# A change to a kernel

A Trainium2 kernel in Tile for eight cores. Each change is traced through the code before it is run; then its result is given, and at the end why.

## The inputs

From the reference program:

~~~python
D_MODEL = 1024
BATCH = 1
SEQ = 512
DEPTH = 2
CTX_LEN = 256
GRID_W = 64
N_MIXERS = 3
N_MOD = 9
MACARON_WEIGHT = 0.5
D_FF = 256 * ((8 * D_MODEL // 3 + 255) // 256)
NORM_EPS = 1e-6
ROPE_THETA = 10000.0
Q_BLOCK = 128
DA_HEAD_DIM = 64
DA_HEADS = D_MODEL // (2 * DA_HEAD_DIM)
DA_WIDTH = DA_HEADS * 2 * DA_HEAD_DIM
HG_KEY = 128
HG_VAL = 128
HG_HEADS = D_MODEL // HG_VAL
HG_KW = HG_HEADS * HG_KEY
HG_VW = HG_HEADS * HG_VAL
HG_CHUNK = 64
GQA_HEAD_DIM = 128
GQA_Q_HEADS = D_MODEL // GQA_HEAD_DIM
GQA_KV_HEADS = GQA_Q_HEADS // 4
GQA_GROUP = GQA_Q_HEADS // GQA_KV_HEADS
GQA_Q_W = GQA_Q_HEADS * GQA_HEAD_DIM
GQA_KV_W = GQA_KV_HEADS * GQA_HEAD_DIM
N_DA = (DEPTH + N_MIXERS - 1) // N_MIXERS
N_HG = (DEPTH + N_MIXERS - 2) // N_MIXERS
N_GQA = (DEPTH + N_MIXERS - 3) // N_MIXERS
kernel_name = "hybrid_interleaved_dit_block"
_drawn_inputs = setup_float32
def setup_float32(seed: int = 0) -> dict:
    key = jax.random.key(0)
    ks = jax.random.split(key, 24)
    def nrm(k, shape, scale):
        return scale * jax.random.normal(k, shape, jnp.float32)
    def gain(k, shape):
        return 1.0 + 0.02 * jax.random.normal(k, shape, jnp.float32)
    return {
        "x": nrm(ks[0], (BATCH, SEQ, D_MODEL), 1.0),
        "c": nrm(ks[1], (BATCH, D_MODEL), 1.0),
        "ctx": nrm(ks[2], (BATCH, CTX_LEN, D_MODEL), 1.0),
        "c_ctx": nrm(ks[3], (D_MODEL,), 1.0),
        "w_mod": nrm(ks[4], (DEPTH, D_MODEL, N_MOD * D_MODEL), 0.5 * D_MODEL ** -0.5),
        "b_mod": nrm(ks[5], (DEPTH, N_MOD * D_MODEL), 0.01),
        "norm_g": gain(ks[6], (DEPTH, 6, D_MODEL)),
        "ffn_w_in": nrm(ks[7], (DEPTH, 2, D_MODEL, 2 * D_FF), D_MODEL ** -0.5),
        "ffn_w_out": nrm(ks[8], (DEPTH, 2, D_FF, D_MODEL), D_FF ** -0.5),
        "da_w_qkv": nrm(ks[9], (N_DA, D_MODEL, 3 * DA_WIDTH), D_MODEL ** -0.5),
        "da_lambda": nrm(ks[10], (N_DA, 4, DA_HEAD_DIM), 0.1),
        "da_subln": gain(ks[11], (N_DA, 2 * DA_HEAD_DIM)),
        "da_w_o": nrm(ks[12], (N_DA, DA_WIDTH, D_MODEL), DA_WIDTH ** -0.5),
        "hg_w_in": nrm(ks[13], (N_HG, D_MODEL, 3 * HG_KW + 2 * HG_VW), D_MODEL ** -0.5),
        "hg_lower_bound": nrm(ks[14], (2, DEPTH, HG_KW), 0.5),
        "hg_norm": gain(ks[15], (N_HG, HG_VAL)),
        "hg_w_o": nrm(ks[16], (N_HG, HG_VW, D_MODEL), HG_VW ** -0.5),
        "gqa_w_qkv": nrm(ks[17], (N_GQA, D_MODEL, GQA_Q_W + 2 * GQA_KV_W), D_MODEL ** -0.5),
        "gqa_q_norm": gain(ks[18], (N_GQA, GQA_HEAD_DIM)),
        "gqa_k_norm": gain(ks[19], (N_GQA, GQA_HEAD_DIM)),
        "gqa_w_o": nrm(ks[20], (N_GQA, GQA_Q_W, D_MODEL), GQA_Q_W ** -0.5),
    }
def setup_float32(seed=0):
    import zlib
    import numpy as np
    out = dict(_drawn_inputs(seed))
    spreads = {}
    factors = {'norm_g': 3.425, 'da_subln': 7.79, 'hg_lower_bound': 5.276, 'hg_norm': 8.0}
    for name, (base, spread) in spreads.items():
        noise = np.random.default_rng([zlib.crc32(name.encode()), seed]).standard_normal(out[name].shape)
        drawn = base * np.exp(spread * noise) if base else spread * noise
        out[name] = jnp.asarray(drawn.astype(out[name].dtype))
    for name, factor in factors.items():
        out[name] = (out[name] * factor).astype(out[name].dtype)
    return out
def setup_inputs():
    return {k: jnp.asarray(v).astype(jnp.bfloat16) for k, v in setup_float32(0).items()}
~~~

## The kernel

This version passes the check below. Parts that the changes do not touch are left out, as marked.

~~~python
import contextlib
import math
import numpy as np
import ml_dtypes
import concourse.bass as bass
from concourse import mybir
BF = mybir.dt.bfloat16
F32 = mybir.dt.float32
HF = mybir.dt.float16
AF = mybir.ActivationFunctionType
OP = mybir.AluOpType
AX = mybir.AxisListType
GROUPS = [list(range(8))]
EPS = 1e-6
D = 1024
FF = 2816
FS = 352
FT = (128, 128, 96)
# ... lines 19 to 24 stand in the diff
    return {
        "ctx": (None, AXES, None),
        "ffn_w_out": (None, None, AXES, None),
# ... lines 28 to 31 left out
def _const_bf16():
# ... lines 33 to 37 left out
    ones_d = np.full((128, 128), 1.0 / D)
# ... lines 39 to 43 left out
    while b < 128:
        same = (s // (2 * b)) == (t // (2 * b))
        diff = ((s // b) % 2) != ((t // b) % 2)
        masks.append(same & diff)
        b *= 2
    cols = [ident, perm, ones_d, ones_h] + [m.astype(np.float64) for m in masks]
    return np.concatenate(cols, axis=1).astype(ml_dtypes.bfloat16)
# ... lines 51 to 61 left out
class Plan:
    LAT = {"P": 0.10, "A": 0.12, "V": 0.10, "G": 0.12, "S": 0.0, "D": 0.0}
    def __init__(self):
        self.free = {e: 0.0 for e in self.LAT}
        self.live = []
# ... lines 67 to 72 stand in the diff
        self.live.append(th)
        self._next(th, None)
        return th[5]
    def fire(self, name, t):
        self.events[name] = t
# ... lines 78 to 81 left out
    def _next(self, th, val):
        try:
            th[3] = th[2].send(val)
            while th[3][0] == "prio":
                th[0] = th[3][1]
                th[3] = th[2].send(None)
        except StopIteration as e:
            th[3] = None
            th[5]["done"] = e.value if e.value is not None else 0.0
            th[4] = "end"
    def run(self):
        while True:
# ... lines 94 to 97 left out
            while moved:
                moved = False
                for th in list(self.live):
                    if th[4] == "end":
                        continue
                    r = th[3]
                    if r[0] == "wait" and r[1] in self.events:
                        self._next(th, self.events[r[1]])
                        moved = True
                    elif r[0] == "join" and r[1]["done"] is not None:
                        self._next(th, r[1]["done"])
                        moved = True
            best = None
            for th in self.live:
                if th[4] == "end":
                    continue
                r = th[3]
                if r[0] == "op":
                    key = (max(self.free[r[1]], r[3]), th[0], r[3])
                elif r[0] == "get":
# ... lines 118 to 120 left out
                    key = (max(sorted(p.values())[r[3] - 1], r[2]), th[0], r[2])
                else:
                    continue
                if best is None or key < best[0]:
                    best = (key, th)
            if best is None:
                live = [t for t in self.live if t[4] != "end"]
                if not live:
                    return
# ... lines 130 to 135 stand in the diff
                self.free[e] = start + r[2]
                self._next(th, start + r[2] + self.LAT[e])
            else:
                p = self.pools[r[1]]
                got = sorted(p, key=lambda k: (max(p[k], start), k))[:r[3]]
                self._next(th, [(i, p.pop(i)) for i in got])
def op(e, cost, *deps):
    return ("op", e, cost, max(deps) if deps else 0.0)
def P(cost, *deps):
    return op("P", cost, *deps)
def A(cost, *deps):
    return op("A", cost, *deps)
def V(cost, *deps):
    return op("V", cost, *deps)
def G(cost, *deps):
    return op("G", cost, *deps)
MC = 0.1313
class K:
# ... lines 154 to 161 left out
    def after(self, inst, dep, why="pace"):
# ... lines 163 to 180 left out
    def banks(self, n, dt=F32, t=0.0):
        got = yield ("get", "ps", t, n)
# ... lines 183 to 186 left out
    def slot(self, shape, dt, name, t=0.0):
        ((i, tr),) = yield ("get", "z", t, 1)
        return i, self.z.tile(shape, dt, name=name, tag=f"z{i}"), tr
    def zfree(self, i, t):
# ... lines 191 to 201 stand in the diff
            with tc.collective(replica_groups=GROUPS, shared_outs=[dst], sems=1, stream=stream) as cc:
                (r,) = cc.sems
                with self.queued():
# ... lines 205 to 211 stand in the diff
        def emit():
            if self.sent is not None:
                tc.hold_ready_signals(GROUPS, self.sent, stream=stream)
            with tc.collective(replica_groups=GROUPS, shared_outs=[dst], shared_ins=[src], sems=1, stream=stream) as cc:
                (r,) = cc.sems
                with self.queued():
# ... lines 218 to 224 stand in the diff
        c = 0.115 + n * 0.00072
        t = yield A(c, t)
        nc.scalar.activation(e, in_, AF.Exp, scale=-1.0)
        t = yield A(c, t)
        nc.scalar.activation(e, e, AF.Ln, bias=1.0)
        t = yield A(c, t)
        nc.scalar.activation(out, e, AF.Exp, scale=-1.0)
        return t
# ... lines 233 to 239 stand in the diff
        nc.scalar.activation(r, ps[:, 0:n], AF.Ln, bias=self.eps[:])
        self.bfree(b, t)
# ... lines 242 to 244 left out
    def stat_x(self, src, c, t):
        nc, tk = self.nc, TK[c]
# ... lines 247 to 252 left out
    def vc(self, c):
        return 0.065 + TK[c] * 8 / 960
    def mul_u(self, src, vec, c, t):
        u = self.w.tile([128, 8, TK[c]], F32, name="u", tag="u" + c, bufs=2)
        t = yield V(self.vc(c), t)
        self.nc.vector.tensor_mul(u[:], src, self.bc(vec, TK[c]))
        self.uu[c] = u
# ... lines 260 to 265 stand in the diff
            r, tr = yield from self.stat_x(x[:], c, t)
            u = self.w.tile([128, 8, tk], F32, name="u", tag="u" + c, bufs=2)
            tu = yield V(self.vc(c), tr)
            nc.vector.tensor_mul(u[:], x[:], self.bcm(r[:], 8))
            tv = yield ("wait", vecname[0])
            Av, Sv = self.vecs[vecname[1]][:, self.cond[c], :], self.vecs[vecname[2]][:, self.cond[c], :]
            t = yield V(self.vc(c), tu, tv)
            nc.vector.tensor_mul(u[:], u[:], self.bc(Av, tk))
        else:
            tv = yield ("wait", vecname[0])
            Av, Sv = self.vecs[vecname[1]][:, self.cond[c], :], self.vecs[vecname[2]][:, self.cond[c], :]
            hu = self.plan.spawn(self.mul_u(x[:], Av, c, max(t, tv)), self.PG)
# ... lines 278 to 283 left out
        t = yield V(self.vc(c), t)
        nc.vector.tensor_add(h[:], u[:], self.bc(Sv, tk))
# ... lines 286 to 294 stand in the diff
        gg = self.vecs[vec][:, self.cond[c], :]
        hu = self.plan.spawn(self.mul_u(y, gg, c, max(t, tv)), self.PG)
# ... lines 297 to 304 left out
    def copy(self, eng, out, in_):
        if eng == "A":
            self.nc.scalar.copy(out, in_)
        else:
            self.nc.vector.tensor_copy(out, in_)
    def out_bank(self, c, g, part, terms, t, fin):
        nc, n = self.nc, 8 * TK[c]
        nd = 512 // n
        b, py, tb = yield from self.bank(t=t)
        for j in range(nd):
# ... lines 315 to 321 stand in the diff
        i_ = py[:].rearrange("p (d s t) -> p d s t", d=nd, s=8)
        if g % 2 == 0:
            t = yield A(0.478, t)
            self.nc.scalar.copy(o, i_)
        else:
            t = yield V(0.598, t)
            self.nc.vector.tensor_copy(o, i_)
        self.bfree(b, t)
        return t
    def out_proj(self, c, terms, t):
        tk = TK[c]
        part = self.w.tile([128, 8, 8, tk], BF, name="part", tag="part" + c)
        fin = []
        for g in range(tk // 8):
            yield from self.out_bank(c, g, part, terms, t, fin)
        for f in fin:
# ... lines 338 to 341 left out
        t = yield from self.reducescatter(red[:], part[:].rearrange("p s d t -> p s (d t)"), c, t)
        return t
    def proj(self, c, ps, lhs, t, tb):
        nc, tk, hall = self.nc, TK[c], self.hall[c]
        for q in range(2):
            te = yield P(4 * 8 * tk / 1950, t, tb)
# ... lines 348 to 350 left out
        return te
    def gate_act(self, pg, sg, e, t):
        t = yield from self.sigmoid(sg, pg, e, t, 384)
        t = yield V(0.465, t)
        self.nc.vector.tensor_mul(sg, sg, pg)
        return t
    def ffn_in_small(self, c, win, hid, t, tw):
# ... lines 358 to 360 left out
        for gu in range(2):
            b, pg, tb = yield from self.bank(t=t)
            banks.append((b, pg))
            for ft in range(3):
                f0 = gu * FS + ft * 128
                tp = yield from self.proj(c, pg[:, ft * 128:ft * 128 + 128], lambda kt: win[:, kt, f0:f0 + 128], t, tb)
# ... lines 367 to 373 stand in the diff
        self.bfree(banks[0][0], tg)
        self.bfree(banks[1][0], t)
# ... lines 376 to 378 left out
    def swiglu(self, b, pg, sz, hid, t):
        nc = self.nc
        z, s, tz = yield from self.slot([128, 512], F32, "sg", t)
        sg, e = s[0:sz, 0:256], s[0:sz, 256:512]
        t = yield from self.sigmoid(sg, pg[0:sz, 0:256], e, max(t, tz), 256)
        t = yield V(0.335, t)
        nc.vector.tensor_mul(sg, sg, pg[0:sz, 0:256])
        t = yield V(0.335, t)
        nc.vector.tensor_mul(hid, sg, pg[0:sz, 256:512])
        self.bfree(b, t)
        self.zfree(z, t)
        return t
    def ffn_in(self, c, win, hid, t, tw):
        hs = []
        for ft, sz in enumerate(FT):
            b, pg, tb = yield from self.bank(t=t)
            for gu in range(2):
# ... lines 396 to 402 stand in the diff
        return t
    def ffn(self, c, key, t):
        tw = yield ("wait", "win" + key)
        win = self.W["win" + key]
        hid = self.w.tile([128, 3, 8 * TK[c]], BF, name="hid", tag="hid" + c)
        if c == "c":
            t = yield from self.ffn_in(c, win, hid, t, tw)
        else:
            t = yield from self.ffn_in_small(c, win, hid, t, tw)
        self.plan.fire("in" + key + c, t)
        tw = yield ("wait", "wout" + key)
        wout = self.W["wout" + key]
        terms = []
        for ft, sz in enumerate(FT):
            terms.append((lambda dt, ft=ft, sz=sz: wout[0:sz, ft, dt * 128:dt * 128 + 128], hid[0:sz, ft, :]))
        t = yield from self.out_proj(c, terms, max(t, tw))
        self.plan.fire("out" + key + c, t)
        return t
    def piece(self, out, in_, nbytes, depth=2):
        t = self.wt[-depth] if len(self.wt) >= depth else 0.0
        t = yield op("D", nbytes / 345e3, t)
# ... lines 424 to 426 left out
        self.wq.append(d)
        self.wt.append(t + 2.2)
        return t + 2.2
    def load_win(self, key, depth=2):
# ... lines 431 to 433 left out
        yield G(0.2)
# ... lines 435 to 441 left out
        self.plan.fire("win" + key, t)
    def load_wout(self, key, depth=2):
        i, j = int(key[0]), int(key[1])
        wo = self.ins["ffn_w_out"][i, j]
        wout = self.w.tile([128, 3, D], BF, name="wout" + key, tag="wout", bufs=2)
# ... lines 447 to 449 left out
        self.plan.fire("wout" + key, t)
    def load_cols(self, name, src, blocks, depth=2):
# ... lines 452 to 457 left out
        self.plan.fire(name, tt)
    def load_mod(self, layer, t0, ntile, depth=2):
        name = f"wm{layer}_{t0}"
        wm = self.w.tile([128, 8, ntile * 128], BF, name=name, tag="wm" if ntile > 2 else "wm0")
        src = self.ins["w_mod"][layer].rearrange("(k p) f -> p k f", p=128)
        nq = 2 if ntile == 2 else 4
        k = 8 // nq
        for q in range(nq):
            t = yield from self.piece(wm[:, q * k:q * k + k, :],
                                      src[:, q * k:q * k + k, bass.ds(self.pid * (ntile * 128) + t0 * 128, ntile * 128)],
                                      ntile * 128 * 128 * k * 2, depth)
        self.W[name] = wm
        self.plan.fire(name, t)
    def weights(self):
# ... lines 472 to 483 left out
        self.plan.fire("rope", t)
        wo0 = w.tile([128, D], BF, name="wo0", tag="wo")
        t = yield from self.piece(wo0[:], ins["da_w_o"][0], 262144)
        self.W["wo0"] = wo0
        self.plan.fire("wo0", t)
        yield from self.load_win("01", 1)
        yield from self.load_wout("01", 1)
        yield ("wait", "mod0b")
        yield from self.load_mod(1, 0, 9, 1)
        for c in "c" + LAT:
            yield ("wait", "out00" + c)
        yield from self.load_win("10", 1)
        yield from self.load_wout("10", 1)
        for c in "c" + LAT:
            yield ("wait", "qkv" + c)
        yield from self.load_cols("whg", ins["hg_w_in"][0], (1, 2, 3, 0, 4), 1)
        for c in "c" + LAT:
            yield ("wait", "da" + c)
        wo1 = w.tile([128, D], BF, name="wo1", tag="wo")
        t = yield from self.piece(wo1[:], ins["hg_w_o"][0], 262144)
        self.W["wo1"] = wo1
        self.plan.fire("wo1", t)
        for c in "c" + LAT:
            yield ("wait", "out01" + c)
        yield from self.load_win("11", 1)
        yield from self.load_wout("11", 1)
    def mod_part(self, layer, t0, ntile, t):
        nc = self.nc
        name = f"wm{layer}_{t0}"
        tw = yield ("wait", name)
        wm = self.W[name]
        b, ps, tb = yield from self.bank(t=max(t, tw))
        for j in range(ntile):
            te = yield P(0.3, t, tw, tb)
# ... lines 518 to 520 left out
        mine = self.w.tile([128, 2 * ntile], F32, name=f"mmine{layer}_{t0}")
        t = yield V(0.09, te)
        nc.vector.tensor_copy(mine[:], ps[:, 0:2 * ntile])
        self.bfree(b, t)
        al = self.w.tile([128, 8, 2 * ntile], F32, name=f"mall{layer}_{t0}")
        t = yield from self.allgather(al[:], mine[:], "m", t, 0.3)
        m = self.w.tile([128, 8 * ntile, 2], F32, name=f"m{layer}_{t0}")
        nt = 8 * ntile
        t = yield V(0.07 + 2 * nt * 0.00104, t)
        nc.vector.tensor_add(m[:], al[:].rearrange("p r (j c) -> p (r j) c", c=2),
                             self.bc(self.bT[:, layer * 72 + t0:layer * 72 + t0 + nt], 2))
        return m, t
    def modvec(self, eng, kind, m, off, layer, gi, name, t):
        nc = self.nc
        a = self.w.tile([128, 2, 8], F32, name=name)
        src = m[:, off:off + 8, :].rearrange("p k c -> p c k")
        g = self.gT[:, (layer * 6 + gi) * 8:(layer * 6 + gi) * 8 + 8]
        t = yield V(0.09, t)
        if kind == "s":
            nc.vector.tensor_copy(a[:], src)
        elif kind == "a":
            nc.vector.scalar_tensor_tensor(a[:], src, 1.0, self.bcm(g, 2), OP.add, OP.mult)
        else:
            nc.vector.scalar_tensor_tensor(a[:], src, kind, self.bcm(g, 2), OP.mult, OP.mult)
        self.vecs[name] = a
        return t
# ... lines 547 to 553 stand in the diff
        o = lambda k: k * 8 - 16
        for k, kind, gi, name in ((2, 0.5, 1, "g00"), (4, "a", 2, "a0m"), (3, "s", 0, "s0m"), (5, 1.0, 3, "g0m"),
# ... lines 556 to 562 stand in the diff
                                  (3, "s", 0, "s1m"), (5, 1.0, 3, "g1m"), (7, "a", 4, "a11"), (6, "s", 0, "s11"),
                                  (8, 0.5, 5, "g11")):
            t = yield from self.modvec("v", kind, m, k * 8, 1, gi, name, t)
        self.plan.fire("mod1", t)
    def transpose_rows(self, rows, n, out, t):
        b, ps, tb = yield from self.bank(BF, t)
        t = yield P(0.1, t, tb)
# ... lines 570 to 574 left out
    def start_cond(self):
# ... lines 576 to 585 left out
        self.plan.fire("scT", t)
    def start_x(self):
        nc, w = self.nc, self.w
        b, xp, tb = yield from self.bank(BF, 4.5)
        t = yield P(0.6, 4.5)
        for k in range(8):
            nc.tensor.transpose(xp[:, k * 96:k * 96 + 96], self.xrow[0:96, k * 128:k * 128 + 128], self.ident[0:96, 0:96])
        for c, o in (("c", 0), ("a", 32), ("b", 48), ("d", 64), ("e", 80)):
            tk = TK[c]
# ... lines 595 to 597 left out
            self.plan.fire("x" + c, t)
# ... lines 599 to 603 left out
    def start_rows(self):
        nc, ins, w = self.nc, self.ins, self.w
        self.grow = w.tile([96, 128], BF, name="grow")
        yield from self.row_dma(2.5, self.grow[:], ins["norm_g"].rearrange("i j (k p) -> (i j k) p", p=128))
        self.brow = w.tile([72, 2, 128], BF, name="brow")
        yield from self.row_dma(4.5, self.brow[:], ins["b_mod"].rearrange("i (k p) -> k i p", p=128))
        self.plan.spawn(self.late_rows(), 2)
        self.bT = w.tile([128, 144], F32, name="bT")
# ... lines 612 to 617 stand in the diff
        yield from self.row_dma(11.0, self.srow[0:4, :], ins["hg_lower_bound"].rearrange("a b p -> (a b) p"))
        yield from self.row_dma(11.0, self.srow[4:5, :], ins["hg_norm"][:, :])
        yield from self.row_dma(11.0, self.srow[5:6, :], ins["da_subln"][:, :])
        self.lp = w.tile([128, 4, 64], BF, name="lp")
        yield from self.row_dma(11.0, self.lp[:], ins["da_lambda"][0].partition_broadcast(128))
        t = yield from self.transpose_rows(self.brow[:, 1, :], 72, self.bT[:, 72:144], 16.0)
        self.sT = w.tile([128, 6], F32, name="sT")
        t = yield from self.transpose_rows(self.srow, 6, self.sT[:], 16.0)
        yield from self.lam(t)
        self.plan.fire("rows", t)
        yield from self.hg_init(t)
    def body(self):
        tc, nc, ins, w = self.tc, self.nc, self.ins, self.w
        plan = self.plan
# ... lines 632 to 634 left out
        self.wq, self.wt, self.W = [], [], {}
        self.x, self.hall, self.red, self.vecs, self.uu = {}, {}, {}, {}, {}
        self.cond = {"c": 1, "a": 0, "b": 0, "d": 0, "e": 0}
        self.V0 = ("mod0", "a00", "s00")
        self.PG, self.PO = 0, 1
# ... lines 640 to 661 left out
        plan.spawn(self.weights(), 9)
        plan.spawn(self.start_cond(), 0)
        plan.spawn(self.start_x(), 1)
        plan.spawn(self.start_rows(), 2)
        plan.spawn(self.modulation(), 1.5)
        self.qT = w.tile([128, 768], HF, name="qT")
        self.kT = w.tile([128, 768], HF, name="kT")
        self.vN = w.tile([128, 6, 128], BF, name="vN")
        self.hgs, self.qg = {}, {}
# ... lines 671 to 677 stand in the diff
        t = yield ("wait", "x" + c)
        t = yield from self.pre_norm(c, self.V0, t)
        t = yield from self.ffn(c, "00", t)
        t = yield from self.post(c, "mod0b", "g00", t)
        t = yield from self.pre_norm(c, ("mod0b", "a0m", "s0m"), t)
        t = yield from self.da_qkv(c, n, t)
        o, t = yield from self.da_attend(c, n, t)
        tw = yield ("wait", "wo0")
        wo = self.W["wo0"]
        t = yield from self.out_proj(c, [(lambda dt: wo[:, dt * 128:dt * 128 + 128], o)], max(t, tw))
        plan.fire("da" + c, t)
        t = yield from self.post(c, "mod0b", "g0m", t)
        t = yield from self.pre_norm(c, ("mod0b", "a01", "s01"), t)
        t = yield from self.ffn(c, "01", t)
        t = yield from self.post(c, "mod0b", "g01", t)
        t = yield from self.pre_norm(c, ("mod1", "a10", "s10"), t)
        t = yield from self.ffn(c, "10", t)
        t = yield from self.post(c, "mod1", "g10", t)
        t = yield from self.pre_norm(c, ("mod1", "a1m", "s1m"), t)
        if c == "c":
            yield from self.hg_ctx(t)
            return
        o, t = yield from self.hg_lat(c, n - 1, t)
        tw = yield ("wait", "wo1")
        wo = self.W["wo1"]
        t = yield from self.out_proj(c, [(lambda dt: wo[:, dt * 128:dt * 128 + 128], o)], max(t, tw))
        t = yield from self.post(c, "mod1", "g1m", t)
        t = yield from self.pre_norm(c, ("mod1", "a11", "s11"), t)
        t = yield from self.ffn(c, "11", t)
        t = yield from self.post(c, "mod1", "g11", t)
        yield from self.finish(c, n - 1, t)
    def finish(self, c, n, t):
        nc, w, tk = self.nc, self.w, TK[c]
# ... lines 711 to 713 left out
        b, ps, tb = yield from self.bank(BF, t)
        t = yield P(0.6, t, tb)
        for k in range(8):
            nc.tensor.transpose(ps[0:tk, k * 128:k * 128 + 128], xb[:, k * tk:k * tk + tk], self.ident)
        z, ob, tz = yield from self.slot([tk, 1024], BF, "ob", t)
        t1 = yield V(0.6, t, tz)
        nc.vector.tensor_copy(ob[:, 0:512], ps[0:tk, 0:512])
        t = yield A(0.5, t)
        nc.scalar.copy(ob[:, 512:1024], ps[0:tk, 512:1024])
        fin = w.tile([tk, 8, 1024], BF, name="fin", tag="wm" if n % 2 == 0 else "win", bufs=1 if n % 2 == 0 else 2)
        t = yield from self.allgather(fin[:], ob[:], c, max(t, t1), 0.0456 * tk)
        nc.sync.dma_start(out=self.outs[0][0, n * 128:n * 128 + 128, :].rearrange("(r t) d -> t r d", t=tk), in_=fin[:])
# ... lines 726 to 745 left out
    def vnat(self, src, nt, outs, t, b):
        nc = self.nc
        z, vT, tz = yield from self.slot([128, 128 * nt], BF, "vT", t)
        t = yield A(0.12 + nt * 0.072, t, tz)
        nc.scalar.copy(vT[:], src)
        if b is not None:
            self.bfree(b, t)
        b, tp, tb = yield from self.bank(BF, t)
        t = yield P(0.07 * nt, t, tb)
        for tt in range(nt):
            nc.tensor.transpose(tp[:, tt * 128:tt * 128 + 128], vT[:, tt * 128:tt * 128 + 128], self.ident)
        self.zfree(z, t)
        t = yield V(0.065 + nt * 0.133, t)
        nc.vector.tensor_copy(outs, tp[:, 0:128 * nt].rearrange("p (a b) -> p a b", a=nt))
        self.bfree(b, t)
        return t
    def vproj(self, c, wt, col, outs, t):
        n = 8 * TK[c]
        b, ps, tb = yield from self.bank(t=t)
        t = yield from self.proj(c, ps[:, 0:n], lambda kt: wt[:, kt, col * 128:col * 128 + 128], t, tb)
        t = yield from self.vnat(ps[:, 0:n], n // 128, outs, t, b)
        return t
    def projs(self, c, wt, cols, t):
        n = 8 * TK[c]
        b, ps, tb = yield from self.bank(t=t)
        for i, col in enumerate(cols):
            t2 = yield from self.proj(c, ps[:, i * n:i * n + n], lambda kt: wt[:, kt, col * 128:col * 128 + 128], t, tb)
        return b, ps, t2
    def da_qkv(self, c, n, t):
        nc = self.nc
        tw = yield ("wait", "wqkv")
        wt = self.W["wqkv"]
        t = max(t, tw)
# ... lines 779 to 792 stand in the diff
            tq = yield A(0.21, tq)
            nc.scalar.copy(raw[:, 128:256], ps[:, 128:256])
            self.bfree(b, tq)
            tr = yield ("wait", "rope")
# ... lines 797 to 801 left out
            tg = yield G(0.6, tq, tz1, tr)
            nc.gpsimd.tensor_mul(t1[:], raw[:].rearrange("p (a b) -> p a b", a=2), self.bcm(C, 2))
            b, pr, tb = yield from self.bank(t=tq)
            tq = yield P(0.14, tq, tb)
            nc.tensor.matmul(pr[:, 0:256], self.perm, raw[:], start=True, stop=True)
            self.zfree(z, max(tq, tg))
            z2, t2, tz2 = yield from self.slot([128, 2, 128], F32, "rt2", tq)
            tq = yield V(0.335, tq, tr, tz2)
# ... lines 810 to 812 left out
            yield V(0.2, tq, tg)
            nc.vector.tensor_add(self.kT[:, o:o + 128], t1[:, 1, :], t2[:, 1, :])
            tq = yield V(0.2, tq, tg)
# ... lines 816 to 818 left out
        tv = yield ("join", hv)
        tq = max(tq, tv)
        self.plan.fire("qkv" + c, tq)
        return tq
    def da_attend(self, c, n, t):
        nc = self.nc
        yield ("wait", "rows")
        if c != "c":
            for s in "c" + LAT:
                ts = yield ("wait", "qkv" + s)
# ... lines 829 to 831 left out
            b, oT, tb = self.oab
            oT = oT[:, (n - 1) * 128:n * 128]
            q0 = 128 + n * 128
        else:
# ... lines 836 to 842 stand in the diff
            t = max(t, th)
        z, sq, tz = yield from self.slot([128, m], BF, "osq", t)
        zr, r, tz2 = yield from self.slot([128, m], F32, "ro", t)
        ts = yield A(0.12 + m * 0.0006, t, tz)
        nc.scalar.activation(sq[:], oT[:, 0:m], AF.Square)
# ... lines 848 to 851 left out
        nc.vector.scalar_tensor_tensor(o[:], oT[:, 0:m], self.sub[:], r[:], OP.mult, OP.mult)
# ... lines 853 to 860 left out
    def da_half(self, m, q0, half, nh, t, out):
        nc, w = self.nc, self.w
        lo, hi = 64 * m, 64 * m + 64
        key = f"{q0}_{m}"
        neg = w.tile([128, 2], F32, name="neg" + key)
        sps = []
        got = yield from self.banks(nh, t=t)
        for b, ps, tb in got:
            h = len(sps)
            tp = yield P(half / 1950, t, tb)
            nc.tensor.matmul(ps[:, 0:half], self.qT[lo:hi, q0:q0 + 128],
                             self.kT[lo:hi, h * half:(h + 1) * half], start=True, stop=True)
            tm = yield V(0.065 + half / 960, tp)
            nc.vector.tensor_reduce(neg[:, h:h + 1], ps[:, 0:half], AX.X, OP.max, negate=True)
            sps.append((b, ps))
        if nh == 2:
            ng = w.tile([128, 1], F32, name="ng" + key)
            tm = yield V(0.07, tm)
            nc.vector.tensor_tensor(ng[:], neg[:, 0:1], neg[:, 1:2], OP.min)
            ng = ng[:]
        else:
            ng = neg[:, 0:1]
        z, p, tz = yield from self.slot([128, 768], BF, "p", tm)
        l = w.tile([128, 2], F32, name="l" + key)
        for h in range(nh):
            te = yield A(0.13 + half * 0.00072, tm, tz)
            b, ps = sps[h]
            nc.scalar.activation(p[:, h * half:(h + 1) * half], ps[:, 0:half], AF.Exp, bias=ng, accum_out=l[:, h:h + 1])
            self.bfree(b, te)
        r = w.tile([128, 1], F32, name="r" + key)
        if nh == 2:
            te = yield V(0.07, te)
            nc.vector.tensor_add(r[:], l[:, 0:1], l[:, 1:2])
            te = yield V(0.07, te)
            nc.vector.reciprocal(r[:], r[:])
        else:
            te = yield V(0.07, te)
            nc.vector.reciprocal(r[:], l[:, 0:1])
        out[m] = (z, p, r, te)
        return te
    def da_unit(self, c, n, q0, oT, t):
        nc = self.nc
        nk = 256 if c == "c" else 768
# ... lines 904 to 910 stand in the diff
        z1, p1, r1, t1 = out[1]
        t1 = yield V(0.345, t1)
        nc.vector.tensor_scalar(p1[:, 0:nk], p1[:, 0:nk], r1[:], self.lamv[:], OP.mult, OP.mult)
        t = yield V(0.75 if nh == 2 else 0.3, t0, t1)
        a = p0
        nc.vector.scalar_tensor_tensor(a[:, 0:nk], p0[:, 0:nk], r0[:], p1[:, 0:nk], OP.mult, OP.subtract)
        self.zfree(z1, t)
        b, tp, tb = yield from self.bank(BF, t)
        t = yield P(nk / 128 * 0.07, t, tb)
        for k in range(nk // 128):
            nc.tensor.transpose(tp[:, k * 128:k * 128 + 128], a[:, k * 128:k * 128 + 128], self.ident)
        self.zfree(z0, t)
        z, aT, tz = yield from self.slot([128, 768], BF, "aT", t)
        t = yield A(0.55 if nh == 2 else 0.25, t, tz)
        nc.scalar.copy(aT[:, 0:nk], tp[:, 0:nk])
        self.bfree(b, t)
        t = yield P(nk / 128 * 0.07, t)
        for k in range(nk // 128):
            nc.tensor.matmul(oT, self.vN[:, k, :], aT[:, k * 128:k * 128 + 128],
                             start=(k == 0), stop=(k == nk // 128 - 1))
        self.zfree(z, t)
        return t
    def hg_init(self, t):
# ... lines 934 to 948 left out
        self.plan.fire("lb", t)
    def hg_gates(self, c, t):
        nc, w = self.nc, self.w
        L = 8 * TK[c]
        PT = L * 3 // 2
        tw = yield ("wait", "whg")
        tl = yield ("wait", "lb")
        t0 = max(t, tw)
# ... lines 957 to 963 stand in the diff
        self.zfree(z2, t)
        T = w.tile([128, 2 * L + 2], F32, name="hf" + c)
# ... lines 966 to 979 left out
        return T, kr, v, hv, t1
    def kr_nat(self, c, kr, name, t):
        nc = self.nc
        L = 8 * TK[c]
        PT, nt = L * 3 // 2, L // 128
        b, tp, tb = yield from self.bank(BF, t)
        t = yield P(0.15 * nt, t, tb)
        for d in range(2):
            for tt in range(nt):
                q = d * nt + tt
                nc.tensor.transpose(tp[:, q * 128:q * 128 + 128], kr[:, d * PT + tt * 128:d * PT + tt * 128 + 128], self.ident)
        o = self.w.tile([128, 2, nt, 128], BF, name=name)
        t = yield A(0.12 + 0.18 * nt, t)
        nc.scalar.copy(o[:], tp[:, 0:L * 2].rearrange("p (a b c) -> p a b c", a=2, b=nt))
# ... lines 994 to 1008 left out
    def level(self, e, which, L, T, x, b, t):
        t = yield (V(0.065 + L / 960, t) if e == "V" else G(0.12 + L * 0.002, t))
# ... lines 1011 to 1014 left out
    def level_T(self, e, c, L, T, b, t):
        nb = L // b
        T2 = self.w.tile([128, nb + 2], F32, name="T2" + c, tag=f"T{c}{b}")
        tv = T[:, 0:2 * nb].rearrange("p (d n h) -> p d n h", d=2, h=2)
        t = yield (V(0.065 + nb / 960, t) if e == "V" else G(0.15 + nb * 0.0021, t))
        eng = self.nc.vector if e == "V" else self.nc.gpsimd
        eng.tensor_mul(T2[:, 0:nb].rearrange("p (d n) -> p d n", d=2), tv[:, :, :, 0], tv[:, :, :, 1])
        return T2, t
    def hg_ctx(self, t):
        nc = self.nc
        T, kr, v, hv, t = yield from self.hg_gates("c", t)
        b = 1
        while b < 256:
            tk = yield from self.level("G", "k", 256, T, kr, b, t)
            if b < 128:
                T, t = yield from self.level_T("G", "c", 256, T, b, t)
            b *= 2
        kn, t = yield from self.kr_nat("c", kr, "knc", tk)
        tv = yield ("join", hv)
        t = max(t, tv)
        self.S = []
        for d in range(2):
            bk, ps, tb = yield from self.bank(t=t)
            t1 = yield P(0.13, t, tb)
# ... lines 1039 to 1044 left out
            self.S.append(S)
        self.plan.fire("Sc", t1)
    def masked(self, c, b, pa, lv, v, oT, t):
        nc = self.nc
        z, at, tz = yield from self.slot([128, 128], BF, "att", t)
        t = yield V(0.2, t, tz)
        nc.vector.tensor_mul(at[:], pa[:, 0:128], self.masks[lv])
        self.bfree(b, t)
        t = yield P(0.07, t)
        nc.tensor.matmul(oT, v[:, 0, :], at[:], start=self.hstart, stop=False, skip_group_check=True)
        self.hstart = False
        self.zfree(z, t)
# ... lines 1057 to 1063 stand in the diff
        q = qg[:, 0:128]
        qf = w.tile([128, 512], BF, name="qf" + c)
        t1 = t
# ... lines 1067 to 1069 left out
        zk, ks, tz = yield from self.slot([128, 128], BF, "hks", t1)
        tk = yield V(0.13, t1, tz)
        nc.vector.tensor_add(ks[:], kr[:, 0:L], kr[:, PT:PT + L])
        tv = yield ("join", hv)
        if not self.ohg:
            self.ohg = yield from self.bank(t=t)
        bo, oT, tb = self.ohg
        oT = oT[:, n * 128:n * 128 + 128]
        b, pa, tb2 = yield from self.bank(t=t)
# ... lines 1079 to 1085 stand in the diff
            b, pa, tb = yield from self.bank(t=t)
            tp = yield P(0.11, t, tb)
            pv = pa[:, 0:128].rearrange("p (n h b) -> p n h b", h=2, b=bb)
            for d in range(2):
                h = 1 if d == 0 else 0
# ... lines 1091 to 1097 stand in the diff
            tq = yield ("join", hq)
            t = max(tk, tq, tt)
            bb *= 2
            lv += 1
        kn, tn = yield from self.kr_nat(c, kr, "kn" + c, t)
        for m in ms:
            tm = yield ("join", m)
            t = max(t, tm)
# ... lines 1106 to 1113 stand in the diff
        z, sq, tz = yield from self.slot([128, 128], BF, "osq", t)
        zr, r, tz2 = yield from self.slot([128, 256], F32, "ro", t)
        ts = yield A(0.2, t, tz)
        nc.scalar.activation(sq[:], oT, AF.Square)
# ... lines 1118 to 1120 left out
        nc.vector.scalar_tensor_tensor(r[:, 128:256], oT, self.hnorm, r[:, 0:128], OP.mult, OP.mult)
# ... lines 1122 to 1129 left out
    def hg_scan(self, d):
        nc = self.nc
        t = yield ("wait", "Sc")
        S = self.S[d]
        order = [0, 1, 2, 3] if d == 0 else [3, 2, 1, 0]
        for i, n in enumerate(order):
            tl = yield ("wait", "lat" + LAT[n])
            T, kn, v, qf, oT = self.hgs[n]
            z, Sb, tz = yield from self.slot([128, 128], BF, "Sb", t)
            ts = yield V(0.14, t, tz)
            nc.vector.tensor_copy(Sb[:], S[:])
            to = yield P(0.07, ts, tl)
            nc.tensor.matmul(oT, Sb[:], qf[:, d * 192:d * 192 + 128], start=False, stop=True, skip_group_check=True)
            self.zfree(z, to)
            self.plan.fire(f"scan{d}{n}", to)
            if i < 3:
                b, ps, tb = yield from self.bank(t=tl)
                tp = yield P(0.07, tl, tb)
                nc.tensor.matmul(ps[:, 0:128], kn[:, d, 0, :], v[:, 0, :], start=True, stop=True)
                S2 = self.w.tile([128, 128], F32, name=f"S{d}{n}")
                t = yield V(0.2, t, tp)
                nc.vector.scalar_tensor_tensor(S2[:], S[:], T[:, d:d + 1], ps[:, 0:128], OP.mult, OP.add)
                self.bfree(b, t)
                S = S2
def kernel(tc, ins, outs):
    K(tc, ins, outs).run()
~~~

## The check

Each version is built for the chip and then run in the instruction-level simulator with its race detector on. The run must end, and the outputs must be finite and agree with the reference within bounds. A version can fail by a data race, a semaphore race, a deadlock, NaN or inf, wrong values, a read of memory that it has not written, or a refusal by the build. The simulator fills memory that was never written with NaN and refuses most reads of bytes that still belong to an earlier tile. Tile gives a tile its slot at its first write; tiles of one tag take their slots in the order in which the code first writes them, while other ready work may be reordered; a deadlock over slots is found when the kernel is built. The race detector takes semaphore waits and drains, with what follows from them, as order. Queue order serves between TensorE's matmuls and transposes, except in the row-tile case below; on another engine it does not order a compute instruction's write after an earlier compute instruction's read, whatever the distance. It also counts as data races, when nothing orders them, two engines on one PSUM bank and 32-partition quadrant, reads included; two matmuls from different row tiles of one tiling mode into one bank and quadrant; and two Pool instructions in which different Q7 cores both read or both write the same 16 partitions, the cores being counted from each operand's start partition. A wait on an engine's compute instruction covers its earlier compute instructions. Most reads of SBUF or PSUM bytes last written under another tensor's name are refused, padding included.

## Change 1, to the kernel above

~~~diff
--- before.py
+++ after.py
@@ -19,6 +19,8 @@
 LAM_INIT = 0.8 - 0.6 * math.exp(0.0)
 NZ = 12
 LAT = "abde"
+PR = {"glue": 0.5, "c": 4, "a": 4, "b": 4, "d": 4, "e": 4, "lev": 5, "mask": 6, "att": 3.2, "vp": 3.8, "scan": 2, "m1": 7,
+      "copy": 1, "silu": 1.1, "vda": 3}
 TK = {"c": 32, "a": 16, "b": 16, "d": 16, "e": 16}
 AXES = ("core_a", "core_b", "hbm")
 def input_shard_spec():
@@ -67,6 +69,7 @@
         self.events = {}
         self.pools = {}
         self.note = []
+        self.cols = {}
     def spawn(self, gen, prio):
         th = [prio, len(self.live), gen, None, None]
         th.append({"done": None})
@@ -130,6 +133,11 @@
                 raise RuntimeError("plan stuck: " + repr([t[3] for t in live]) + repr(self.pools))
             (start, *_), th = best
             r = th[3]
+            if r[0] == "op" and r[1] == "P":
+                k = int(start / 3.413)
+                if self.cols.get(k - 1, 0) < 3060:
+                    r = (r[0], r[1], r[2] * 1.62, r[3])
+                self.cols[k] = self.cols.get(k, 0) + th[3][2] * 1950
             if r[0] == "op":
                 e = r[1]
                 self.note.append((start, r[2], e, th[0], getattr(th[2], "__name__", "")))
@@ -191,11 +199,16 @@
         self.plan.release("z", i, t)
     def queued(self):
         return self.tc.issue_after(self.sent) if self.sent is not None else contextlib.nullcontext()
-    def exchange(self, t, cost, emit, land):
-        t = yield G(0.7, t)
+    def exchange(self, t, cost, emit, barrier):
+        if barrier:
+            t = yield G(0.1, t)
+            t = yield op("D", 0.02, t)
+            t = yield G(0.3, t + 0.4)
+        else:
+            t = yield G(0.1, t)
         emit()
         t = yield op("D", cost, t + 0.35)
-        return t + land
+        return t + (0.45 if barrier else 0.8)
     def allgather(self, dst, src, stream, t, cost):
         tc = self.tc
         def emit():
@@ -205,7 +218,7 @@
                     inc = cc.remote_dma_broadcast_einops(dst, src, remote_sem=r, repeat="R p f -> S p R f")
                 self.sent = cc.triggers[-1].ins
                 cc.wait_inc(r, inc, acquire=[dst])
-        t = yield from self.exchange(t, cost, emit, 1.6)
+        t = yield from self.exchange(t, cost, emit, False)
         return t
     def reducescatter(self, dst, src, stream, t):
         tc = self.tc
@@ -218,7 +231,7 @@
                     inc = cc.remote_dma_broadcast_einops(dst, src, remote_sem=r, reduce="R p S f -> S p f", op=OP.add)
                 self.sent = cc.triggers[-1].ins
                 cc.wait_inc(r, inc, acquire=[dst], acquire_for_writing=[src])
-        t = yield from self.exchange(t, 0.091 * TK[stream], emit, 2.0)
+        t = yield from self.exchange(t, 0.091 * TK[stream], emit, True)
         return t
     def sigmoid(self, out, in_, e, t, n):
         nc = self.nc
@@ -233,7 +246,7 @@
     def rstd(self, parts, n, ones, r, t):
         nc = self.nc
         b, ps, tb = yield from self.bank(t=t)
-        t = yield P(len(parts) * max(0.05, n / 1950), t, tb)
+        t = yield P(len(parts) * max(0.025, n / 1950), t, tb)
         for i, s in enumerate(parts):
             nc.tensor.matmul(ps[:, 0:n], ones, s, start=(i == 0), stop=(i == len(parts) - 1))
         t = yield A(0.17 + n * 0.0007, t)
@@ -260,6 +273,7 @@
         return t
     def pre_norm(self, c, vecname, t):
         nc, tk = self.nc, TK[c]
+        yield ("prio", PR["glue"])
         x = self.x[c]
         first = vecname is self.V0
         if first:
@@ -286,9 +300,11 @@
         hall = self.w.tile([128, 8, 8 * tk], HF, name="hall", tag="hall" + c)
         t = yield from self.allgather(hall[:], h[:].rearrange("p k t -> p (k t)"), c, t, 0.0456 * tk)
         self.hall[c] = hall
+        yield ("prio", PR[c])
         return t
     def post(self, c, ev, vec, t):
         nc = self.nc
+        yield ("prio", PR["glue"])
         y = self.red[c][:].rearrange("p (k t) -> p k t", k=8)
         x = self.x[c]
         tv = yield ("wait", ev)
@@ -315,7 +331,7 @@
             te = yield P(len(terms) * n / 1950, t, tb)
             for i, (lf, rhs) in enumerate(terms):
                 nc.tensor.matmul(py[:, j * n:j * n + n], lf(nd * g + j), rhs, start=(i == 0), stop=(i == len(terms) - 1))
-        fin.append(self.plan.spawn(self.out_copy(c, b, py, part, g, te), self.PO))
+        fin.append(self.plan.spawn(self.out_copy(c, b, py, part, g, te), PR["copy"]))
     def out_copy(self, c, b, py, part, g, t):
         nd = 64 // TK[c]
         o = part[:, :, nd * g:nd * g + nd, :].rearrange("p s d t -> p d s t")
@@ -367,7 +383,7 @@
             if gu == 0:
                 z, s, tz = yield from self.slot([128, 384], F32, "sg", t)
                 z2, e, tz2 = yield from self.slot([128, 384], F32, "sge", t)
-                hg = self.plan.spawn(self.gate_act(pg[:, 0:384], s[:], e[:], max(tp, tz, tz2)), self.PO)
+                hg = self.plan.spawn(self.gate_act(pg[:, 0:384], s[:], e[:], max(tp, tz, tz2)), PR["silu"])
         tg = yield ("join", hg)
         t = yield V(0.465, tg, tp)
         nc.vector.tensor_mul(hid[:].rearrange("p a b -> p (a b)"), s[:], banks[1][1][:, 0:384])
@@ -396,7 +412,7 @@
                 f0 = gu * FS + ft * 128
                 tp = yield from self.proj(c, pg[0:sz, gu * 256:gu * 256 + 256],
                                           lambda kt: win[:, kt, f0:f0 + sz], max(t, tw), tb)
-            hs.append(self.plan.spawn(self.swiglu(b, pg, sz, hid[0:sz, ft, :], tp), self.PO))
+            hs.append(self.plan.spawn(self.swiglu(b, pg, sz, hid[0:sz, ft, :], tp), PR["silu"]))
         for h in hs:
             th = yield ("join", h)
             t = max(t, th)
@@ -547,7 +563,8 @@
     def modulation(self):
         t = yield ("wait", "scT")
         m, t = yield from self.mod_part(0, 0, 2, t)
-        yield from self.modvec("v", "a", m, 8, 0, 0, "a00", t)
+        tg = yield ("wait", "gT")
+        yield from self.modvec("v", "a", m, 8, 0, 0, "a00", max(t, tg))
         t = yield from self.modvec("v", "s", m, 0, 0, 0, "s00", t)
         self.plan.fire("mod0", t)
         m, t = yield from self.mod_part(0, 16, 7, t)
@@ -556,7 +573,7 @@
                                   (7, "a", 4, "a01"), (6, "s", 0, "s01"), (8, 0.5, 5, "g01")):
             t = yield from self.modvec("v", kind, m, o(k), 0, gi, name, t)
         self.plan.fire("mod0b", t)
-        yield ("prio", 7)
+        yield ("prio", PR["m1"])
         m, t = yield from self.mod_part(1, 0, 9, t)
         yield ("prio", 1.5)
         for k, kind, gi, name in ((1, "a", 0, "a10"), (0, "s", 0, "s10"), (2, 0.5, 1, "g10"), (4, "a", 2, "a1m"),
@@ -612,6 +629,7 @@
         t = yield from self.transpose_rows(self.brow[:, 0, :], 72, self.bT[:, 0:72], 6.9)
         self.gT = w.tile([128, 96], F32, name="gT")
         t = yield from self.transpose_rows(self.grow, 96, self.gT[:], 6.0)
+        self.plan.fire("gT", t)
     def late_rows(self):
         nc, ins, w = self.nc, self.ins, self.w
         self.srow = w.tile([6, 128], BF, name="srow")
@@ -671,7 +689,7 @@
         self.sent = None
         self.oab, self.odone, self.ohg, self.hdone, self.hstart = None, 0, None, 0, True
         for n, c in enumerate("c" + LAT):
-            plan.spawn(self.stream(c, n), 4)
+            plan.spawn(self.stream(c, n), PR[c])
         plan.run()
     def stream(self, c, n):
         plan = self.plan
@@ -779,14 +797,14 @@
         nt = 8 * TK[c]
         b, ps, tq = yield from self.projs(c, wt, (0, 1), t)
         if c == "c":
-            hv = self.plan.spawn(self.vproj(c, wt, 2, self.vN[:, 0:2, :], t), 3)
+            hv = self.plan.spawn(self.vproj(c, wt, 2, self.vN[:, 0:2, :], t), PR["vda"])
             tq1 = yield A(0.29, tq)
             nc.scalar.mul(self.qT[:, 0:256], ps[:, 0:256], 0.125)
             tq = yield V(0.335, tq)
             nc.vector.tensor_copy(self.kT[:, 0:256], ps[:, 256:512])
             self.bfree(b, max(tq, tq1))
         else:
-            hv = self.plan.spawn(self.vproj(c, wt, 2, self.vN[:, n + 1:n + 2, :], t), 3)
+            hv = self.plan.spawn(self.vproj(c, wt, 2, self.vN[:, n + 1:n + 2, :], t), PR["vda"])
             z, raw, tz = yield from self.slot([128, 256], HF, "qkraw", tq)
             tq = yield A(0.21, tq, tz)
             nc.scalar.mul(raw[:, 0:128], ps[:, 0:128], 0.125)
@@ -836,7 +854,7 @@
             b, oT, tb = yield from self.bank(t=t)
             q0 = 0
         m = 8 * TK[c]
-        hs = [self.plan.spawn(self.da_unit(c, n, q0 + qt * 128, oT[:, qt * 128:qt * 128 + 128], t), 3.2 + 0.1 * n + 0.05 * qt)
+        hs = [self.plan.spawn(self.da_unit(c, n, q0 + qt * 128, oT[:, qt * 128:qt * 128 + 128], t), PR["att"] + 0.1 * n + 0.05 * qt)
               for qt in range(m // 128)]
         for h in hs:
             th = yield ("join", h)
@@ -904,7 +922,7 @@
         half = nk if nk <= 512 else nk // 2
         nh = nk // half
         out = {}
-        hs = [self.plan.spawn(self.da_half(m, q0, half, nh, t, out), 3.2 + 0.1 * n + 0.01 * m) for m in range(2)]
+        hs = [self.plan.spawn(self.da_half(m, q0, half, nh, t, out), PR["att"] + 0.1 * n + 0.01 * m) for m in range(2)]
         for h in hs:
             yield ("join", h)
         z0, p0, r0, t0 = out[0]
@@ -957,7 +975,7 @@
         wt = self.W["whg"]
         b, ps, t = yield from self.projs(c, wt, (0, 1) if c == "c" else (0, 1, 3, 4), t0)
         v = w.tile([128, L // 128, 128], BF, name="hv" + c)
-        hv = self.plan.spawn(self.vproj(c, wt, 2, v[:], t0), 3.8)
+        hv = self.plan.spawn(self.vproj(c, wt, 2, v[:], t0), PR["vp"])
         z, s, tz = yield from self.slot([128, 512], F32, "hsg", t)
         z2, e, tz2 = yield from self.slot([128, 512], F32, "hse", t)
         t = yield from self.sigmoid(s[:], ps[:], e[:], max(t, tz, tz2), 512)
@@ -1057,7 +1075,7 @@
         return t
     def hg_lat(self, c, n, t):
         nc, w = self.nc, self.w
-        prio = 3.0 + 0.1 * n
+        prio = PR["lev"] + 0.01 * n
         L, PT = 128, 192
         T, kr, v, hv, t = yield from self.hg_gates(c, t)
         qg = self.qg[c]
@@ -1079,7 +1097,7 @@
         tp = yield P(0.07, tk, tb2)
         nc.tensor.matmul(pa[:, 0:128], ks[:], q, start=True, stop=True)
         self.zfree(zk, tp)
-        ms = [self.plan.spawn(self.masked(c, b, pa, 0, v, oT, max(tp, tv, tb)), prio + 0.05)]
+        ms = [self.plan.spawn(self.masked(c, b, pa, 0, v, oT, max(tp, tv, tb)), PR["mask"] + 0.01 * n)]
         bb, lv = 1, 1
         t = max(t, t1)
         while bb < 128:
@@ -1091,7 +1109,7 @@
                 o = d * PT
                 qv = qf[:, o:o + 128].rearrange("p (n h b) -> p n h b", h=2, b=bb)
                 nc.tensor.matmul(pv[:, :, h, :], kr[:, o:o + 128], qv[:, :, h, :], start=True, stop=True, skip_group_check=True)
-            ms.append(self.plan.spawn(self.masked(c, b, pa, lv, v, oT, tp), prio + 0.05))
+            ms.append(self.plan.spawn(self.masked(c, b, pa, lv, v, oT, tp), PR["mask"] + 0.01 * n))
             hq = self.plan.spawn(self.level("G", "q", L, T, qf, bb, tp), prio)
             tk = yield from self.level("V", "k", L, T, kr, bb, tp)
             T, tt = yield from self.level_T("V", c, L, T, bb, t)
@@ -1106,8 +1124,8 @@
         self.hgs[n] = (T, kn, v, qf, oT)
         self.plan.fire("lat" + c, max(t, tn))
         if n == 0:
-            self.plan.spawn(self.hg_scan(0), 2.0)
-            self.plan.spawn(self.hg_scan(1), 2.1)
+            self.plan.spawn(self.hg_scan(0), PR["scan"])
+            self.plan.spawn(self.hg_scan(1), PR["scan"])
         t0 = yield ("wait", f"scan0{n}")
         t1 = yield ("wait", f"scan1{n}")
         t = max(t0, t1)
~~~

### Trace

1. The hunks, in order.
- Constants: dict `PR` of priorities is added; no buffer.
- `Plan.__init__`: `self.cols` is added, a Python dict.
- `Plan.run`: the cost of a "P" op is scaled by 1.62 when the previous 3.413 window is thin.
- `exchange`: `land` becomes `barrier`; the planned G and D costs change.
- `allgather`, `reducescatter`: pass False or True; the collective lines are untouched.
- `rstd`: a cost floor.
- `pre_norm`, `post`: `yield ("prio", ...)`.
- `out_bank`, `ffn_in_small`, `ffn_in`, `da_qkv`, `da_attend`, `da_unit`, `hg_gates`, `hg_lat`, `hg_scan` spawns: priorities taken from `PR`.
- `modulation`: waits on "gT" before `modvec` "a00"; `start_rows` fires "gT".
- `body`: streams spawn at `PR[c]`.
No hunk changes a shape, an operand expression, a tag expression, a pool or a semaphore. What can change is the order in which instructions are emitted, and with it which bank or slot index `i` a tile gets, since `Plan` resumes the generators in its planned order.

2. `Plan.run`. `r = (r[0], r[1], r[2] * 1.62, r[3])` rebuilds the op tuple with four fields. Later uses are `r[2]` and `self.free[e] = start + r[2]`. `th[3][2]` still holds the unscaled cost because `th[3]` is not replaced. For example, a start of 4.5 gives k = 1; with `cols[0]` below 3060 a cost of 0.6 becomes 0.972 and `cols[1]` gains 1170. A busy window of 3.413 adds up to about 6655, so the next window is unscaled. A "get" has `r[0] == "get"` and skips the branch. It is legal Python, and the key by which `best` was just chosen is not affected, though later keys are, through `self.free[e]`.

3. The new `prio` yields. `_next` loops `while th[3][0] == "prio"`, sets `th[0]`, and sends None. In `pre_norm` the yield comes first, inside the stream's generator, so `th[0]` is the stream's own: 0.5, then `PR[c]` = 4 at the end. `post` sets 0.5 and is followed by `pre_norm`, or by `finish`, which then stays at 0.5. The yielded value is not assigned, so `t` is kept. Every key used (`glue`, `c`, `a`, `b`, `d`, `e`, `lev`, `mask`, `att`, `vp`, `scan`, `m1`, `copy`, `silu`, `vda`) is in the dict.

4. `exchange`. With barrier: G 0.1, D 0.02, G 0.3 at `t + 0.4`, then `emit()`. "D" is in `LAT`, and `piece` already uses it. These yields emit no instruction. After them `emit()` runs without a yield inside, so `hold_ready_signals`, the collective and `self.sent = cc.triggers[-1].ins` stay one block. Two streams therefore cannot interleave within the block, and each next block is chained by `issue_after(self.sent)`. Does the order differ between cores? The plan depends on Python numbers only, not on `self.pid`, so all eight cores trace the same sequence.

5. Could the earlier plan time of `allgather` make a reader be emitted ahead of its writer? The planned tail was 0.7 + 0.35 + cost + 1.6 and is now 0.1 + 0.35 + cost + 0.8, that is 1.4 earlier. A plain read that has no event is the risk. In `modulation`, `modvec` "a00" reads `self.gT`, which `start_rows` writes last. The new `tg = yield ("wait", "gT")` comes before it, and `fire("gT", t)` follows the `transpose_rows` that writes the tile. "s00" reads no gain. That reader is closed by the wait.

6. The neighbour: `mod_part(0, 0, 2, t)` reads `self.bT[:, layer * 72 + t0 ...]` before the gT wait, with no event. bT is transposed from 6.9 and copied soon after: about 0.16 on P plus a copy, so near 7.4. The add needs the `w_mod` piece (524288 bytes / 345e3 = 1.5, plus 2.2), scT, two P ops of 0.3 × 1.62, a copy, then 0.1 + 0.35 + 0.3 + 0.8 and latencies. From the P ops to the add is about 2.9. It would precede bT only if the first P op started before about 4.5. `start_cond` is left out, so the exact scT time is not printed. The slower P model pushes the add later, and the start lies near the x rows' 4.5. This is a thin margin, yet no printed line shows a break.

7. Other reads without an event. Layer 1 reads `bT[:, 72:144]`, written by `late_rows` from 16.0. `load_mod(1, 0, 9, 1)` runs only after "mod0b", itself behind a 1.8 MB piece, and takes 2.36 MB / 345e3 = 6.8 more. `mod_part` waits for that event, which puts the read past 16. The remaining gains belong to later `modvec` calls, after gT. `da_attend` waits for "rows", `hg_gates` for "lb", and `post` for its `ev`.

8. Slots by tag. Does a new order write a tile of a tag before older readers are traced? `load_win("10")` waits for "out00" of all five streams, `load_win("11")` for "out01", `whg` for "qkv", `wo1` for "da". These events are fired after the readers are emitted, whatever the priority. `fin` uses tag "wm" for n = 0 and 2 and "win" for 1 and 3. Stream b takes the slot of win10 and e takes that of win11. Streams a to e have equal priority 4 in `PR`, and e's allgather would have to overtake b's to invert this. Nothing in `PR` favours e.

9. Plan pools. Could `masked` at 6 starve banks? A mask thread holds one bank, gets a slot, then needs only V and P ops, so it always ends. `ffn_in_small` holds one bank while asking for a second: four latent streams hold four of the eight. `da_half` holds one p slot; two halves for each of six units, two of them the context's, make at most the 12 of `NZ`, and `zfree(z0, t)` precedes the aT request. Likely no cycle fills a pool.

10. Accumulation in the shared bank. `start=self.hstart` and `self.hstart = False` run with no yield between them, so exactly one matmul in the `ohg` bank starts, the first emitted. The Trainium skill's PSUM page says that such a start clears the bits of the whole bank, and later matmuls overwrite where bits are clear. `hg_scan` emits its matmul after "lat" of that n, fired after `ms` are joined. Equal scan priorities only alter which direction adds first. Could two streams both see `not self.ohg`? Only if both stand at the bank request at once; the streams are staggered by their collectives and the test itself is unchanged.

11. `level` "q" on G now runs at 5.0 instead of 3.0. The stream joins `hq` before the next `bb`, so qf is final before the next matmul. T tiles have tag `T{c}{b}`, one per level, and Tile orders the accesses in traced order.

12. Weighing. Emission order moves, and with it the bank and slot picks, and Tile derives the waits from that order. The riskiest access is the early read of gain rows, closed by `tg = yield ("wait", "gT")`; the unguarded bT read beside it rests on plan times and remains the main doubt, followed by a double bank request. The forecast is a pass.

Verdict before the run: it passes the check (chance of passing: 77 in 100).

### Result

The version read memory that it had not written, or went out of bounds.

~~~text
concourse.bass_interp.WorkerFailure: Worker process crashed during simulation: 1 (exit code 1), 2 (exit code 1), 4 (exit code 1), 5 (exit code 1), 6 (exit code 1), 7 (exit code 1), 8 (exit code 1)
Worker 1 raised RuntimeError: Attempt to read data for sbuf tensor bT_168 (id: 24) accessed memory that's uninitialized
(The other workers' errors are in this exception's `raised`, and on stderr.)
~~~

## Trying a fix

Step 6 names it: the `tensor_add` in `mod_part` reads `self.bT`, the message's `bT_168`, with no event, and its plan margin failed. The repair must supply an event after each `bT` transpose, awaited before that add; columns 72 to 144 from `late_rows` have the same gap.

~~~diff
--- before.py
+++ after.py
@@ -543,5 +543,6 @@
         m = self.w.tile([128, 8 * ntile, 2], F32, name=f"m{layer}_{t0}")
         nt = 8 * ntile
-        t = yield V(0.07 + 2 * nt * 0.00104, t)
+        tr = yield ("wait", f"bT{layer}")
+        t = yield V(0.07 + 2 * nt * 0.00104, t, tr)
         nc.vector.tensor_add(m[:], al[:].rearrange("p r (j c) -> p (r j) c", c=2),
                              self.bc(self.bT[:, layer * 72 + t0:layer * 72 + t0 + nt], 2))
@@ -628,4 +629,5 @@
         self.bT = w.tile([128, 144], F32, name="bT")
         t = yield from self.transpose_rows(self.brow[:, 0, :], 72, self.bT[:, 0:72], 6.9)
+        self.plan.fire("bT0", t)
         self.gT = w.tile([128, 96], F32, name="gT")
         t = yield from self.transpose_rows(self.grow, 96, self.gT[:], 6.0)
@@ -640,4 +642,5 @@
         yield from self.row_dma(11.0, self.lp[:], ins["da_lambda"][0].partition_broadcast(128))
         t = yield from self.transpose_rows(self.brow[:, 1, :], 72, self.bT[:, 72:144], 16.0)
+        self.plan.fire("bT1", t)
         self.sT = w.tile([128, 6], F32, name="sT")
         t = yield from self.transpose_rows(self.srow, 6, self.sT[:], 16.0)
~~~

Both halves of `bT` are now traced as written before any add that reads them. The new waits come after `bfree(b, t)`, so they hold no plan bank, and the row threads do not wait for modulation, so no cycle arises. No tile or instruction is added. What remains is the changed order elsewhere: a double request for the `ohg` bank, a slot inversion, or a race that the early crash hid. A pass is likelier than not. Chance of passing: 79 in 100.

The patched version passed the check.

The run confirms that both `bT` waits end with no planner deadlock and that the check passes; the patched version was not run on a chip. The patch cures the fault and keeps the whole change. It gives up only the freedom to plan the add ahead of the `bT` copy. The layer 1 event was not tested alone, so its need is not proven. The unguarded `if not self.ohg` remains.

## Why change 1 failed

Tile derives waits from traced order, and `Plan` emits in planned-time order, so a read traced before its writer gets no wait. Before the change the longer allgather plan, 0.7 + 1.6 against 0.1 + 0.8, put this add 1.4 later; the 1.62 factor returns only 0.37 on its own two P ops. That this difference decided the order is worked out from the printed costs, since the lines of `start_cond` that set the start are left out. By the code, a chip would use whatever bytes lay there. This is not run on a chip.

The trace in hindsight. Step 6 reached the place and closed it wrongly: "The slower P model pushes the add later". Set against step 5's own 1.4, that push is 0.37 on the two P ops, and the step showed no further delay that would make up the rest. The step's 2.9 from P ops to add recounts to 2.93, and its bound of about 4.5 follows from its 7.4. But `Plan` picks an op by its planned start, so the copy may be emitted from 6.9 + 0.16 + 0.10 = 7.16, and the bound is nearer 4.2. The step's own 1.5 + 2.2 puts the weights at 3.7 if their load starts at 0, before either bound. It had no line that put the first P op after 4.5, yet let "no printed line shows a break" stand for safety. The new `("wait", "gT")` stands after `mod_part` returns, so it cannot cover the add inside it.

Step 12 called the read of the gain rows the riskiest access, which was false, since that read had its wait and the `bT` read had none. It named the `bT` read as the main doubt and still forecast a pass. Step 10 closed the double `self.ohg` request with streams "staggered by their collectives", which is not a line that orders them. The patched version keeps that code, and no failure there is shown. Step 7 closed the layer 1 read of `bT` by planned times as well; no failure is shown there either, but the patched version gives that read an event.

To carry over. When a change alters the planned costs that decide emission order, a read of a tile written by another planner thread is sure to be emitted after the write only behind an event, a join or a spawn, direct or through other threads, that can only be passed after the write is emitted. Planned times alone do not close it, and a wait placed after the read does not cover it.
